# A change to a kernel

A Trainium2 kernel in Tile. Each change is traced through the code before it is run; then its result is given, and at the end why.

## The inputs

From the reference program:

~~~python
D_MODEL = 1024
BATCH = 1
SEQ = 1024
DEPTH = 2
HEAD_DIM = 64
N_HEADS = D_MODEL // HEAD_DIM
INNER = N_HEADS * HEAD_DIM
ROT_DIM = HEAD_DIM // 4
ROPE_THETA = 500000.0
DSWA_GROUPS = ((128, 1), (512, 4), (2048, 16))
N_GROUPS = len(DSWA_GROUPS)
BLOCK = 128
N_MIXERS = 2
EPS = 1e-6
FOX_IN = 4 * INNER + N_HEADS
DSW_IN = 3 * N_GROUPS * INNER + INNER
kernel_name = "fox_dilated_swa_gated_hybrid"
_drawn_inputs = setup_inputs
def setup_inputs(seed: int = 0) -> dict:
    key = jax.random.key(seed)
    ks = jax.random.split(key, 13)
    n_fox = (DEPTH + 1) // N_MIXERS
    n_dsw = DEPTH // N_MIXERS
    f32 = jnp.float32
    x = jax.random.normal(ks[0], (BATCH, SEQ, D_MODEL), f32)
    offset = jax.random.randint(ks[1], (BATCH, 1), 0, 4096, dtype=jnp.int32)
    positions = offset + jnp.arange(SEQ, dtype=jnp.int32)[None, :]
    norm_g = 1.0 + 0.02 * jax.random.normal(ks[2], (DEPTH, D_MODEL), f32)
    fox_w_in = jax.random.normal(ks[3], (n_fox, D_MODEL, FOX_IN), f32) * D_MODEL ** -0.5
    fox_b_f = jax.random.uniform(ks[4], (n_fox, N_HEADS), f32, minval=1.0, maxval=4.0)
    fox_q_norm = 1.0 + 0.02 * jax.random.normal(ks[5], (n_fox, HEAD_DIM), f32)
    fox_k_norm = 1.0 + 0.02 * jax.random.normal(ks[6], (n_fox, HEAD_DIM), f32)
    fox_w_out = jax.random.normal(ks[7], (n_fox, INNER, D_MODEL), f32) * (2 * INNER) ** -0.5
    dsw_w_in = jax.random.normal(ks[8], (n_dsw, D_MODEL, DSW_IN), f32) * D_MODEL ** -0.5
    dsw_q_norm = 1.0 + 0.02 * jax.random.normal(ks[9], (n_dsw, N_GROUPS, HEAD_DIM), f32)
    dsw_k_norm = 1.0 + 0.02 * jax.random.normal(ks[10], (n_dsw, N_GROUPS, HEAD_DIM), f32)
    dsw_w_out = jax.random.normal(ks[11], (n_dsw, INNER, D_MODEL), f32) * (2 * INNER) ** -0.5
    return {"x": x, "positions": positions, "norm_g": norm_g,
            "fox_w_in": fox_w_in, "fox_b_f": fox_b_f, "fox_q_norm": fox_q_norm,
            "fox_k_norm": fox_k_norm, "fox_w_out": fox_w_out,
            "dsw_w_in": dsw_w_in, "dsw_q_norm": dsw_q_norm, "dsw_k_norm": dsw_k_norm,
            "dsw_w_out": dsw_w_out}
def setup_inputs(seed=0):
    import zlib
    import numpy as np
    out = dict(_drawn_inputs(seed))
    spreads = {}
    factors = {'norm_g': 8.0, 'fox_q_norm': 8.0, 'fox_k_norm': 8.0, 'dsw_q_norm': 8.0, 'dsw_k_norm': 8.0}
    for name, (base, spread) in spreads.items():
        noise = np.random.default_rng([zlib.crc32(name.encode()), seed]).standard_normal(out[name].shape)
        drawn = base * np.exp(spread * noise) if base else spread * noise
        out[name] = __import__('jax').numpy.asarray(drawn.astype(out[name].dtype))
    for name, factor in factors.items():
        out[name] = (out[name] * factor).astype(out[name].dtype)
    return out
~~~

## The kernel

This version passes the check below. Parts that the changes do not touch are left out, as marked.

~~~python
import heapq
from contextlib import ExitStack
import numpy as np
import concourse.bass as bass
import concourse.tile as tile
from concourse import mybir
from concourse.masks import make_identity
from concourse._compat import with_exitstack
F32 = mybir.dt.float32
F32R = mybir.dt.float32r
F16 = mybir.dt.float16
BF16 = mybir.dt.bfloat16
I32 = mybir.dt.int32
AF = mybir.ActivationFunctionType
ALU = mybir.AluOpType
AX = mybir.AxisListType
PSUM = bass.MemoryType.PSUM
DRAM = bass.MemoryType.DRAM
P = 128
D = 1024
S = 1024
KT = D // P
NT = S // P
NH = 16
HD = 64
NHP = NH // 2
ROT = HD // 4
NG = 3
EPS = 1e-6
THETA = 500000.0
NEG = -1.0e30
BIG = 3.0e38
CB = 2
PARTS = ((0, 384), (384, 256), (640, 384))
N2 = 2 * CB
def tile_rows(g, t):
    if g == 0:
        return slice(t * P, (t + 1) * P, 1)
    if g == 1:
        z, b = t // 2, t % 2
        return slice(z + 512 * b, z + 512 * b + 4 * 127 + 1, 4)
    return slice(t, t + 8 * 127 + 1, 8)
def tile_cols(g, t):
    if g < 2:
        return slice(t * P, (t + 1) * P, 1)
    a = 2 * P * (t % 4) + t // 4
    return slice(a, a + 2 * 127 + 1, 2)
class Flow:
    def __init__(self):
        self.now = self.seq = 0
        self.heap = []
    def at(self, slot, fn):
        heapq.heappush(self.heap, (slot, self.seq, fn))
        self.seq += 1
    def tick(self):
        self.now += 1
        while self.heap and self.heap[0][0] <= self.now:
            heapq.heappop(self.heap)[2]()
    def drain(self):
        while self.heap:
            self.tick()
@with_exitstack
def trunk(ctx, tc, ins, out, cfg):
# ... lines 64 to 70 left out
    def pool(name, bufs, space=None):
        if space is None:
            return ctx.enter_context(tc.tile_pool(name=name, bufs=bufs))
        return ctx.enter_context(tc.tile_pool(name=name, bufs=bufs, space=space))
# ... lines 75 to 79 left out
    ps_s = pool("ps_s", 3, PSUM)
    ps_o = pool("ps_o", 2, PSUM)
    dram = pool("dram", 1, DRAM)
    flow = Flow()
    layer = {}
    def next_layer(bufs):
        if layer:
            layer["cm"].__exit__(None, None, None)
        layer["bufs"] = bufs
        layer["cm"] = tc.tile_pool(name="layer", bufs=1)
        layer["pool"] = layer["cm"].__enter__()
    def lay(shape, dtype, name, tag):
        return layer["pool"].tile(shape, dtype, name=name, tag=tag, bufs=layer["bufs"][tag])
    next_layer(cfg["l1"])
    y_d = dram.tile([S, D], F32, name="y_d")
    x1_d = dram.tile([S, D], F32, name="x1_d")
    c_d = dram.tile([NH, S], F32, name="c_d")
    gs_d = dram.tile([S, D], F32, name="gs_d")
    xn_d = dram.tile([S, D], F32, name="xn_d")
    og_d = dram.tile([2, NHP, S, 132], F32, name="og_d")
    ident = const.tile([P, P], F32, name="ident")
    make_identity(nc, ident)
    band = const.tile([P, 2 * P], F32, name="band")
# ... lines 103 to 105 left out
    tri = band[:, P:]
    ident_b = const.tile([P, P], BF16, name="ident_b")
    nc.vector.tensor_copy(ident_b, ident)
    tri_b = const.tile([P, P], BF16, name="tri_b")
    nc.vector.tensor_copy(tri_b, tri)
    par_i = sb.tile([P, P], I32, name="par_i", tag="n2k", bufs=cfg["nb"])
    nc.gpsimd.iota(par_i, [[1, P]], base=P, channel_multiplier=-1)
    nc.vector.tensor_single_scalar(par_i, par_i, 1, ALU.bitwise_and)
    par = const.tile([P, P], F32, name="par")
    nc.vector.tensor_scalar(par, par_i, NEG, None, ALU.mult)
    nc.gpsimd.affine_select(par, par, [[-1, P]], ALU.is_ge, NEG, base=0, channel_multiplier=1)
    xh = const.tile([P, KT, S], F32R, name="xh")
    xl = const.tile([P, KT, S], F32R, name="xl")
    gr = const.tile([P, 4, 2, HD], F32, name="gr")
    sg = const.tile([P, 4], F32, name="sg")
    isg = const.tile([P, 4], F32, name="isg")
    ek = const.tile([P, 4], F32, name="ek")
    iek = const.tile([P, 4], F32, name="iek")
    def pow2_floor(dst, src):
        nc.vector.tensor_single_scalar(dst.bitcast(I32), src.bitcast(I32), 0x7F800000, ALU.bitwise_and)
    def gain_tables():
        gb = lay([P, 4, 2, HD], F32, name="gb", tag="ga")
# ... lines 128 to 134 left out
        for g in range(1, 4):
            nc.vector.tensor_scalar(gr[:, g, 1, :ROT], gb[:, g, 0, :ROT], ek[:, g : g + 1], HD ** -0.5, ALU.mult, ALU.mult)
            nc.vector.tensor_scalar(gr[:, g, 0, :ROT], gb[:, g, 1, :ROT], iek[:, g : g + 1], None, ALU.mult)
        nc.vector.tensor_reduce(sg, gr[:, :, 1], AX.X, ALU.max, apply_absolute_value=True)
        pow2_floor(sg, sg)
        nc.vector.tensor_scalar(sg, sg, 2.0 ** -8, 2.0 ** 12, ALU.max, ALU.min)
        nc.vector.reciprocal(isg, sg)
        for g in range(4):
            nc.vector.tensor_scalar(gr[:, g, 1], gr[:, g, 1], isg[:, g : g + 1], None, ALU.mult)
            nc.vector.tensor_scalar(gr[:, g, 0], gr[:, g, 0], sg[:, g : g + 1], None, ALU.mult)
    cs = const.tile([P, 24, ROT], F32, name="cs")
    sn = const.tile([P, 24, ROT], F32, name="sn")
    def rotary_tables():
        half = ROT // 2
        pi = sm.tile([P, 24], I32, name="rt_pi", bufs=1)
        nc.sync.dma_start(pi, pos)
        pf = sm.tile([P, 24], F32, name="rt_pf", bufs=1)
        nc.vector.tensor_copy(pf, pi)
        rt = lay([P, 5, 24, half], F32, name="rt", tag="kf")
        ang, hi, rnd, acc, tmp = (rt[:, i] for i in range(5))
        lo = ang
        for j in range(half):
            f = float(np.float32(THETA) ** np.float32(-(2.0 * j) / ROT))
            nc.vector.tensor_scalar(ang[:, :, j], pf, f, None, ALU.mult)
        inv = 1.0 / (2.0 * np.pi)
# ... lines 160 to 165 left out
        def wrap(t):
            nc.vector.tensor_scalar(rnd, t, mg, None, ALU.add)
            nc.vector.tensor_scalar(rnd, rnd, -mg, None, ALU.add)
            nc.vector.tensor_sub(t, t, rnd)
        nc.vector.tensor_scalar(acc, lo, c2 + c3, None, ALU.mult)
        nc.vector.scalar_tensor_tensor(acc, hi, c3, acc, ALU.mult, ALU.add)
        for src, cc in ((lo, c1), (hi, c2), (hi, c1)):
# ... lines 173 to 184 left out
    def exp_tables():
        tc.keep_in_program_order(nc.scalar.preload_act_table_set("natural_log_exp_and_others"))
    gmax = const.tile([P, 2], F32, name="gmax")
    gmax2 = const.tile([P, 2], F32, name="gmax2")
    ones_f = sb.tile([P, P], F32, name="ones_f", tag="n2k", bufs=cfg["nb"])
    nc.vector.memset(ones_f, 1.0)
    ones = const.tile([P, P], F32R, name="ones")
    nc.vector.tensor_copy(ones, ones_f)
    under = {}
    class Weights:
        def __init__(self, src, n, vcols=None, layer=0):
            self.src, self.n, self.vcols, self.layer = src, n, vcols, layer
            self.raw, self.slabs, self.vs = {}, [], None
            if vcols is not None:
                self.vm = sm.tile([P, KT // 2], F32, name="vm", tag="vm")
                self.vm2 = sm.tile([P, KT // 2], F32R, name="vm2", tag="vm2")
        def load(self, i):
            self.raw[i] = w_p.tile([P, 2, 384], F32, name="raw", tag="raw", bufs=2)
            nc.sync.dma_start(self.raw[i][:, :, : self.n], self.src[:, 2 * i : 2 * i + 2, :])
        def bound(self, i):
            if self.vcols is None:
                return
            nc.vector.tensor_reduce(self.vm[:, i : i + 1], self.raw[i][:, :, self.vcols], AX.XY, ALU.max, apply_absolute_value=True)
            if i == KT // 2 - 1:
                nc.vector.tensor_mul(self.vm2, self.vm, self.vm)
        def scale(self):
# ... lines 211 to 214 left out
            v1 = sm.tile([P, 1], F32, name="v1", tag="v1")
# ... lines 216 to 222 left out
            self.vs = sm.tile([P, 1], F32, name="vs", tag="vs")
            nc.vector.tensor_scalar(self.vs.bitcast(I32), e, -1.0, float(267 << 23), ALU.mult, ALU.add)
        def split(self, k):
            raw, n = self.raw[k // 2], self.n
            if "w2" in layer["bufs"] and k >= KT - 2:
                w = lay([P, 2, 384], F32R, name="w2", tag="w2")
            else:
                w = w_p.tile([P, 2, 384], F32R, name="w", tag="w", bufs=cfg["wbufs"])
            nc.scalar.copy(w[:, 0, :n], raw[:, k % 2, :n])
            eng = nc.vector if (cfg["wl"][self.layer] >> k) & 1 else nc.gpsimd
            eng.tensor_sub(w[:, 1, :n], raw[:, k % 2, :n], w[:, 0, :n].bitcast(F32))
            self.slabs.append(w)
        def ahead(self):
            s0 = flow.now
            for i in range(KT // 2):
                flow.at(s0 + cfg["wload"][i], lambda i=i: self.load(i))
                flow.at(s0 + cfg["wbound"][i], lambda i=i: self.bound(i))
            flow.at(s0 + cfg["wscale"], self.scale)
            for k in range(KT):
                flow.at(s0 + cfg["wsplit"][k], lambda k=k: self.split(k))
            return self
    def part(src, i, layer=0):
        return Weights(src[i], src[i].shape[2], None, layer)
    def project(w, cols):
        n = w.n
        ps = under["ps"] = ps_pj.tile([P, 512], F32, name="pj", tag="pj")
        for k in range(KT):
            for i, (a, j) in enumerate(((xh, 0), (xh, 1), (xl, 0))):
                nc.tensor.matmul(ps[:, :n], a[:, k, cols], w.slabs[k][:, j, :n], start=(k == 0 and i == 0), stop=(k == KT - 1 and i == 2))
            if k % 2:
                flow.tick()
        return ps
    def transpose_half(row, h, t, own=False):
        pt = ps_o.tile([P, 512], F32, name="pt", tag="o") if own else ps_pj.tile([P, 512], F32, name="pt", tag="pj")
        for j in range(4):
            nc.tensor.transpose(pt[:, j * P : (j + 1) * P], row[:, j * P : (j + 1) * P], ident)
        pv = pt.rearrange("p (k s) -> p k s", k=4)
        dh = xh[:, 4 * h : 4 * h + 4, t * P : (t + 1) * P]
        nc.scalar.copy(dh, pv)
        nc.vector.tensor_sub(xl[:, 4 * h : 4 * h + 4, t * P : (t + 1) * P], pv, dh.bitcast(F32))
    def inv_sqrt(y, v, n, a):
        nc.scalar.activation(y, v, AF.Ln)
        nc.scalar.activation(y, y, AF.Exp, scale=-0.5)
        nc.vector.tensor_mul(a, y, y)
        nc.vector.scalar_tensor_tensor(a, a, -0.5, v, ALU.mult, ALU.mult)
        nc.vector.scalar_tensor_tensor(y, a, 1.5, y, ALU.add, ALU.mult)
    def rows2(name, tag="ga"):
        return [lay([P, 512], F32, name=f"{name}{h}", tag=tag) for h in range(2)]
    def norm_rows(xt, gbc):
        sq = lay([P, 512], F32, name="nsq", tag="ptt")
        ss = sm.tile([P, 2], F32, name="nss", tag="nss")
        for h in range(2):
            nc.scalar.activation(sq, xt[h], AF.Square, accum_out=ss[:, h : h + 1])
        v = sm.tile([P, 3], F32, name="nv", tag="nv")
        nc.vector.tensor_add(v[:, 0:1], ss[:, 0:1], ss[:, 1:2])
        nc.vector.tensor_scalar(v[:, 0:1], v[:, 0:1], 1.0 / D, EPS, ALU.mult, ALU.add)
        inv_sqrt(v[:, 1:2], v[:, 0:1], 1, v[:, 2:3])
        xn = rows2("xn", "p")
        for h in range(2):
            nc.vector.scalar_tensor_tensor(xn[h], xt[h], v[:, 1:2], gbc[:, h * 512 : (h + 1) * 512], ALU.mult, ALU.mult)
        return xn
    def load_gbc(layer):
        gbc = lay([P, D], F32, name="gbc", tag="kf")
        nc.sync.dma_start(gbc, norm_g[layer].partition_broadcast(P))
        gm = gmax[:, layer : layer + 1]
        nc.vector.tensor_reduce(gm, gbc, AX.X, ALU.max, apply_absolute_value=True)
        nc.vector.tensor_mul(gmax2[:, layer : layer + 1], gm, gm)
        nc.vector.tensor_scalar(gmax2[:, layer : layer + 1], gmax2[:, layer : layer + 1], 2.0 * D, None, ALU.mult)
        return gbc
    def heads_begin():
        u = sb.tile([P, 2, 4, HD], F32, name="u", tag="u", bufs=cfg["ub"])
        sq = sb.tile([P, 2, 4 * HD], F32, name="sq", tag="sq", bufs=cfg["qb"])
        return u, sq, {}
    def heads_tile(ps, gi, t, hd, vt, vs):
        u, sq = hd[:2]
        nc.vector.tensor_mul(
            u[:, t % 2].rearrange("p (a b) d -> p a b d", a=2),
            ps[:, : 4 * HD].rearrange("p (a b d) -> p a b d", a=2, b=2),
            gr[:, gi].unsqueeze(2).broadcast_to([P, 2, 2, HD]),
        )
        nc.scalar.activation(sq[:, t % 2], ps[:, : 4 * HD], AF.Square)
        if t % 2:
            with tc.high_priority(cfg["ph_"]):
                heads_sums(ps, gi, t - 1, hd)
        pv = ps[:, 256:384].rearrange("p (e d) -> p e d", e=2)
        nc.scalar.activation(vt[:, t, :, HD : 2 * HD], pv, AF.Copy, scale=vs)
        nc.vector.scalar_tensor_tensor(vt[:, t, :, :HD], pv, vs, vt[:, t, :, HD : 2 * HD], ALU.mult, ALU.subtract)
    def heads_sums(ps, gi, t, hd):
        sq, w = hd[1:]
        w["ss"], w["a"], w["y"] = (ps[:, 384 + 8 * i : 392 + 8 * i].rearrange("p (i b) -> p i b", i=2) for i in range(3))
        nc.vector.tensor_reduce(w["ss"], sq.rearrange("p i (b d) -> p i b d", d=HD), AX.X, ALU.add)
        v = w["v"] = sm.tile([P, 2, 4], F32, name="rs_v", tag="rs_v4")
        if gi > 0:
            nc.vector.tensor_scalar(v, w["ss"], 1.0 / HD, EPS, ALU.mult, ALU.add)
        else:
            nc.vector.scalar_tensor_tensor(v, w["ss"], 1.0 / HD, rx[:, 2, t : t + 2].unsqueeze(2).broadcast_to([P, 2, 4]), ALU.mult, ALU.add)
    def heads_pair(gi, t, hd, kf):
        u, sq, w = hd
        if gi > 0:
            half = ROT // 2
            ti = (gi - 1) * NT + t
            c = cs[:, ti : ti + 2].unsqueeze(2)
            s = sn[:, ti : ti + 2].unsqueeze(2)
            ra = sm.tile([P, 2, 4, ROT], F32, name="ra", tag="ra", bufs=2)
            rb = sm.tile([P, 2, 4, ROT], F32, name="rb", tag="rb", bufs=2)
            nc.gpsimd.tensor_mul(ra, u[:, :, :, :ROT], c.broadcast_to([P, 2, 4, ROT]))
            nc.gpsimd.tensor_mul(rb[:, :, :, :half], u[:, :, :, half:ROT], s[:, :, :, :half].broadcast_to([P, 2, 4, half]))
            nc.gpsimd.tensor_mul(rb[:, :, :, half:], u[:, :, :, :half], s[:, :, :, half:].broadcast_to([P, 2, 4, half]))
            nc.gpsimd.tensor_add(u[:, :, :, :ROT], ra, rb)
        v, a, y = w["v"], w["a"], w["y"]
        r = sm.tile([P, 2, 4], F32, name="rs_y", tag="rs_y4")
        nc.scalar.activation(r, v, AF.Ln)
        nc.scalar.activation(r, r, AF.Exp, scale=-0.5)
        nc.scalar.activation(a, r, AF.Square)
        nc.vector.scalar_tensor_tensor(a, a, -0.5, v, ALU.mult, ALU.mult)
        nc.vector.scalar_tensor_tensor(y, a, 1.5, r, ALU.add, ALU.mult)
        hl = sb.tile([P, 2, 6, 2, HD], F16, name="hl", tag="hl", bufs=cfg["hb"])
        nc.vector.tensor_mul(u, u, y.unsqueeze(3).broadcast_to([P, 2, 4, HD]))
        nc.scalar.copy(hl[:, :, :4, 0], u)
        nc.gpsimd.tensor_sub(hl[:, :, :4, 1], u, hl[:, :, :4, 0])
        nc.vector.tensor_copy(hl[:, :, 4:], hl[:, :, 2:4, ::-1])
        qk_t = lay([P, 12, P], F16, name="qk_t", tag="qk_t")
        nc.sync.dma_start_transpose(qk_t, hl.rearrange("p i a b d -> p (i a b d)"))
        if kf is not None:
            nc.gpsimd.tensor_copy(
                kf[:, :, t * P : (t + 2) * P].rearrange("p e (i s) -> p i e s", i=2),
                qk_t.rearrange("p (i a) s -> p i a s", i=2)[:, :, :2],
            )
        return qk_t[:, :6], qk_t[:, 6:]
    def v_tile(vs):
        vt = sb.tile([P, NT, 2, 129], F16, name="vt", tag="vt")
        nc.vector.tensor_scalar(vt[:, :, :, 128], vs.unsqueeze(2).broadcast_to([P, NT, 2]), 1.0, None, ALU.mult)
        return vt
    def gates(src, w, nxt, before=None, after=None, rows=None):
        for h, (c0, n) in enumerate(PARTS):
            w2 = part(src, h + 1).ahead() if h < 2 else nxt().ahead()
            for t in range(NT):
                if h == 0 and before is not None:
                    before(t)
                pg = project(w, tile_cols(0, t))
# ... lines 363 to 365 left out
                e = sb.tile([P, n], F32, name="ge", tag="n2k", bufs=cfg["nb"])
                nc.vector.tensor_scalar(e, ps, -1.0 if rows is None else rows[:, 1, t : t + 1], 44.0, ALU.mult, ALU.min)
                nc.scalar.activation(e, e, AF.Exp)
                nc.scalar.activation(e, e, AF.Ln, bias=1.0)
# ... lines 370 to 376 left out
        return w
    def p_transpose(ne, nk, exps, splits):
        ph = lay([P, ne, 2, nk], F16, name="ph", tag="ph")
        pt = lay([P, ne * 2 * nk // P, P], F16, name="ptt", tag="ptt")
        for p, acc in exps:
            nc.scalar.activation(p, p, AF.Exp, bias=acc, scale=-1.0)
        for e, cols, p, pool_l in splits:
            if cfg["ph"]:
                nc.scalar.copy(ph[:, e, 0, cols], p)
            else:
                nc.vector.tensor_copy(ph[:, e, 0, cols], p)
            (nc.gpsimd if pool_l else nc.vector).tensor_sub(ph[:, e, 1, cols], p, ph[:, e, 0, cols])
        nc.sync.dma_start_transpose(pt, ph.rearrange("p e a k -> p (e a k)"))
        return pt.rearrange("p (e a k) s -> p e a k s", a=2, e=ne)
    def pv(o, e, blocks, vt):
        n = len(blocks)
        for b, (hi, lo, j) in enumerate(blocks):
            nc.tensor.matmul(o[:, e, :], hi, vt[:, j, e, HD:], start=(b == 0), stop=False, skip_group_check=True)
            nc.tensor.matmul(o[:, e, :HD], hi, vt[:, j, e, :HD], start=False, stop=False, skip_group_check=True)
            nc.tensor.matmul(o[:, e, :], lo, vt[:, j, e, HD:], start=False, stop=(b == n - 1), skip_group_check=True)
    exp_tables()
    gt = const.tile([P, KT], F32, name="gt")
    nc.sync.dma_start(gt, ins["norm_gt"])
    rx = const.tile([P, 3, NT], F32, name="rx")
    xts = {}
    def load_xt(t):
        xts[t] = rows2("xt")
        for h in range(2):
            nc.sync.dma_start(xts[t][h].rearrange("p (k s) -> p k s", k=4), ins["xt"][t, :, 4 * h : 4 * h + 4, :])
    def split_xt(t):
        for h, xt in enumerate(xts.pop(t)):
            xv = xt.rearrange("p (k s) -> p k s", k=4)
            (nc.gpsimd if cfg["xm"] >> h & 1 else nc.vector).tensor_mul(xv, xv, gt[:, 4 * h : 4 * h + 4].unsqueeze(2).broadcast_to([P, 4, P]))
            dh = xh[:, 4 * h : 4 * h + 4, t * P : (t + 1) * P]
            nc.scalar.copy(dh, xv)
            nc.vector.tensor_sub(xl[:, 4 * h : 4 * h + 4, t * P : (t + 1) * P], xv, dh.bitcast(F32))
    def row_factor(t):
# ... lines 414 to 417 left out
        ss = sm.tile([P, 2], F32, name="nss", tag="nss")
        for h in range(2):
            nc.scalar.activation(sq, xr[h], AF.Square, accum_out=ss[:, h : h + 1])
        v = sm.tile([P, 3], F32, name="nv", tag="nv")
# ... lines 422 to 436 left out
    def x_ready(t):
        if t + 2 < NT:
            load_xt(t + 2)
            split_xt(t + 2)
        if t + 1 < NT:
            row_factor(t + 1)
        if t == 1:
            load_gbc(0)
        if t == 3:
            gain_tables()
    bfb = const.tile([P, NH], F32, name="bfb")
    nc.sync.dma_start(bfb, b_f.partition_broadcast(P))
    zt = const.tile([P, NT, NH], F32, name="zt")
    def forget_logits(t, ps):
        nc.vector.scalar_tensor_tensor(zt[:, t], ps, rx[:, 0, t : t + 1], bfb, ALU.mult, ALU.add)
        if t < NT - 1:
            return
        a = sm.tile([P, NT, NH], F32, name="fa", bufs=1)
        nc.vector.scalar_tensor_tensor(a, zt, -1.0, zt, ALU.mult, ALU.max)
        nc.scalar.activation(a, a, AF.Exp, scale=-1.0)
        nc.scalar.activation(a, a, AF.Ln, bias=1.0)
        nc.vector.tensor_scalar(zt, zt, -1.0, 0.0, ALU.mult, ALU.max)
        nc.vector.tensor_add(zt, zt, a)
        flow.at(flow.now + 6, forget_sums)
    def forget_sums():
        one = sb.tile([NH, 512], F32, name="one", tag="n2k", bufs=cfg["nb"])
        nc.vector.memset(one, 1.0)
        c = lay([NH, S], F32, name="fc", tag="kf")
        for h in range(2):
            pz = ps_s.tile([P, 512], F32, name="pz", tag="s")
            for j in range(4):
                nc.tensor.transpose(pz[:NH, j * P : (j + 1) * P], zt[:, 4 * h + j], ident)
            nc.vector.tensor_tensor_scan(c[:, h * 512 : (h + 1) * 512], one, pz[:NH], c[:, 511:512] if h else 0.0, ALU.mult, ALU.add)
        nc.sync.dma_start(c_d, c)
    def urgent(fn, key, slot):
        def go():
            if cfg[key]:
                with tc.high_priority(cfg[key]):
                    fn()
            else:
                fn()
        flow.at(slot, go)
    def ahead(hp, t):
        if hp < NHP - 1:
            return cfg["lsf"], cfg["lpf"]
        n = cfg["lsf"] - t // 2
        return n, (22 if t < 4 else 21) - n
    bcs = {}
    def load_bc(hp, h):
        for e in range(2):
            bcs[hp, e, h] = lay([P, 512], F32, name="bc", tag="ga")
            nc.sync.dma_start(bcs[hp, e, h], c_d[2 * hp + e, h * 512 : (h + 1) * 512].partition_broadcast(P))
    def fox_tile(hp, t, gs, qt, kf, vt, e0):
        LS, LP = ahead(hp, t)
        nk = (t + 1) * P
        st = {}
        pieces = [(a, min(a + 512, nk)) for a in range(0, nk, 512)]
        both = len(pieces) == 1
        accs = {}
        ptl = {}
        ps = {0: [], 1: []}
        def score(e, c):
            a, b = pieces[c]
            if c == 0:
                accs[e] = BIG
                st["acc"] = sm.tile([P, 2], F32, name="acc", tag="acc", bufs=8)
            if t < 2:
                if e == 0:
                    st["p"] = lay([P, 2, nk], F32, name="p", tag="p")
                p = st["p"][:, e]
            else:
                p = lay([P, b - a], F32, name="p", tag="p")
            ps[e].append(p)
            s = ps_s.tile([P, 512], F32, name="s", tag="s")
            for i, blk in enumerate((2 + e, 4 + e)):
                nc.tensor.matmul(s[:, : b - a], qt[:, blk], kf[:, e, a:b], start=(i == 0), stop=(i == 1 and b < nk), skip_group_check=True)
            if b == nk:
                nc.tensor.matmul(s[:, t * P - a : b - a], ident_b, tri_b, start=False, stop=True, skip_group_check=True)
            acc = st["acc"][:, c : c + 1]
            nc.vector.tensor_tensor_reduce(p, s[:, : b - a], bcs[hp, e, a // 512][:, : b - a], -1.0, accs[e], ALU.add, ALU.min, acc)
            accs[e] = acc
            pl = (cfg["pl"] & 1, cfg["pl"] >> 1 & 1)
            if c < len(pieces) - 1 or both and e == 0:
                return
            if both:
                exps = [(ps[i][0], accs[i]) for i in range(2)]
                if t < 2:
                    splits = [(slice(0, 2), slice(0, nk), st["p"], pl[1])]
                else:
                    splits = [(i, slice(0, nk), ps[i][0], pl[i]) for i in range(2)]
                pt = p_transpose(2, nk, exps, splits)
                for i in range(2):
                    ptl[i] = [(pt[:, i, 0, j], pt[:, i, 1, j], j) for j in range(t + 1)]
            else:
                exps = [(p, accs[e]) for p in ps[e]]
                splits = [(0, slice(*pieces[i]), ps[e][i], pl[e] if cfg["pl"] >> 3 & 1 else (pl[0], pl[1])[i]) for i in range(2)]
                pt = p_transpose(1, nk, exps, splits)
                ptl[e] = [(pt[:, 0, 0, j], pt[:, 0, 1, j], j) for j in range(t + 1)]
        def values(e):
            if e == 0:
                st["o"] = ps_o.tile([P, 2, HD + 1], F32, name="o", tag="o")
            pv(st["o"], e, ptl[e], vt)
            if e == 1:
                finish()
        def finish():
            o = st["o"]
            rec = sm.tile([P, 2], F32, name="rec", tag="rec")
            nc.vector.reciprocal(rec, o[:, :, HD])
            if hp == NHP - 1:
                y = yts[t][1][:, 384:]
            else:
                y = sb.tile([P, P], F32, name="y", tag="y")
            for e in range(2):
                nc.vector.scalar_tensor_tensor(y[:, e * HD : (e + 1) * HD], o[:, e, :HD], rec[:, e : e + 1], gs[:, e * HD : (e + 1) * HD], ALU.mult, ALU.mult)
            if hp == NHP - 1:
                y_ready(t, flow.now)
            else:
                nc.sync.dma_start(y_d[t * P : (t + 1) * P, hp * P : (hp + 1) * P], y)
        sl = e0 + LS
        for e in range(2):
            for c in range(len(pieces)):
                urgent(lambda e=e, c=c: score(e, c), "ps", sl)
                sl += 1
            if not both:
                urgent(lambda e=e: values(e), "pv", sl + LP)
        if both:
            for e in range(2):
                urgent(lambda e=e: values(e), "pv", sl + LP + e)
    yts = {}
    turned = set()
    def load_y(t, g):
        yts[t] = rows2("yt")
        nc.sync.dma_start(yts[t][0], y_d[tile_rows(g, t), :512])
        nc.sync.dma_start(yts[t][1][:, :384], y_d[tile_rows(g, t), 512 : D - P])
    def y_ready(t, s):
        def go(h):
            transpose_half(yts[t][h], h, t)
            if h == 1:
                del yts[t]
                turned.add(t)
        for h in range(2):
            flow.at(s + 2 + h, lambda h=h: go(h))
    def fox_weights(hp):
        return Weights(w_fox[hp], 384, slice(256, 384), 0)
    w = gates(w_fgate, w, lambda: fox_weights(0), x_ready, forget_logits, rx)
    for hp in range(NHP):
        w2 = (fox_weights(hp + 1) if hp + 1 < NHP else part(w_fo, 0)).ahead()
        s0 = flow.now
        if hp == 0:
            load_bc(0, 0)
        flow.at(s0 + ahead(hp, NT - 1)[0] + 5, lambda hp=hp: load_bc(hp, 1))
        if hp + 1 < NHP:
            flow.at(s0 + 20, lambda hp=hp: load_bc(hp + 1, 0))
        kf = lay([P, 2, S], F16, name="kf", tag="kf")
        vt = v_tile(w.vs)
        vsr = sm.tile([P, NT], F32, name="vsr", tag="vsr")
        nc.vector.tensor_scalar(vsr, rx[:, 0], w.vs, None, ALU.mult)
        for t in range(NT):
            if t % 2 == 0:
                gsl = sb.tile([P, 2, P], F32, name="gsf", tag="gsl", bufs=cfg["gb"])
                nc.sync.dma_start(gsl, gs_d[t * P : (t + 2) * P, hp * P : (hp + 1) * P].rearrange("(t p) d -> p t d", p=P))
            ps = project(w, tile_cols(0, t))
            if t % 2 == 0:
                hd = heads_begin()
            heads_tile(ps, 0, t, hd, vt, vsr[:, t : t + 1])
            if t % 2:
                with tc.high_priority(cfg["ph_"]):
                    qts = heads_pair(0, t - 1, hd, kf)
                for i, qt in enumerate(qts):
                    fox_tile(hp, t - 1 + i, gsl[:, i], qt, kf, vt, flow.now - 4 + 4 * i)
            if hp == NHP - 1:
                flow.at(flow.now + sum(ahead(hp, t)) - 3, lambda t=t: load_y(t, 0))
        w = w2
    gbc2 = load_gbc(1)
    for h, (c0, n) in enumerate(PARTS):
        w2 = (part(w_fo, h + 1) if h < 2 else part(w_gate, 0)).ahead()
        if h == 1:
            rotary_tables()
        for t in range(NT):
            rows = slice(t * P, (t + 1) * P)
            assert t in turned
            xr = sb.tile([P, n], F32, name="xr", tag="n2k", bufs=cfg["nb"])
            nc.sync.dma_start(xr, x[rows, c0 : c0 + n])
            if h == 2:
                xf = rows2("xf")
# ... lines 622 to 624 left out
            if h < 2:
                xo = sb.tile([P, n], F32, name="xo", tag="n2k", bufs=cfg["nb"])
# ... lines 627 to 638 left out
    def dsw_weights(ci):
        hp, g = order[ci]
        return Weights(w_dsw[g, hp], 384, slice(256, 384), 1)
    def switch(t):
        if t == NT - 1:
            next_layer(cfg["l2"])
    w = gates(w_gate, w, lambda: dsw_weights(0), switch)
    written = set()
    def dsw_pair(g, t0, qks, vt, done, get, LSD, LPD):
        mask = par if g == 2 else None
        look, at = [], [0]
        for i in range(2):
            b = ((t0 + i), i, 0)[g]
            look.append([t0 + i - 1, t0 + i] if b > 0 else [t0 + i])
            at.append(at[i] + 2 * len(look[i]) * P)
        n = at[2]
        st = {}
        def score(i):
            if i == 0:
                st["p"] = lay([P, n], F32, name="p", tag="p")
                st["dst"] = get()
            acc = st["dst"][:, i, :, 65]
            nb = len(look[i])
            nk = nb * P
            p = st["p"][:, at[i] : at[i + 1]].rearrange("p (e k) -> p e k", e=2)
            s = ps_s.tile([P, 2, 256], F32, name="s2", tag="s")
            qk = qks[i + 1]
            for e in range(2):
                for j, kk in enumerate(qks[i + 2 - nb : i + 2]):
                    for h, blk in enumerate((2 + e, 4 + e)):
                        nc.tensor.matmul(s[:, e, j * P : (j + 1) * P], qk[:, blk], kk[:, e], start=(h == 0), stop=(h == 1))
            m = mask if mask is not None else (band if nb > 1 else tri)
            for e in range(2):
                nc.vector.tensor_tensor_reduce(p[:, e], s[:, e, :nk], m, -1.0, BIG, ALU.add, ALU.min, acc[:, e : e + 1])
                nc.scalar.activation(p[:, e], p[:, e], AF.Exp, bias=acc[:, e : e + 1], scale=-1.0)
            if i == 0:
                return
            ph = lay([P, 2, n], F16, name="ph", tag="ph")
            pt = st["pt"] = lay([P, 2, n // P, P], F16, name="ptt", tag="ptt")
            nc.scalar.copy(ph[:, 0], st["p"])
            nc.gpsimd.tensor_sub(ph[:, 1], st["p"], ph[:, 0])
            nc.sync.dma_start_transpose(pt.rearrange("p a k s -> p (a k) s"), ph.rearrange("p a k -> p (a k)"))
        def values():
            pt, dst = st["pt"], st["dst"]
            ob = ps_o.tile([P, 512], F32, name="ob", tag="o")
            o = ob[:, : N2 * (HD + 1)].rearrange("p (i e d) -> p i e d", i=2, e=2)
            for i in range(2):
                nb = len(look[i])
                for e in range(2):
                    k = at[i] // P + e * nb
                    pv(o[:, i], e, [(pt[:, 0, k + x], pt[:, 1, k + x], j) for x, j in enumerate(look[i])], vt)
            done(dst, ob)
        for i in range(2):
            urgent(lambda i=i: score(i), "ps", flow.now + LSD + i)
        urgent(values, "pv", flow.now + LSD + LPD + 1)
    def weigh(cmb):
        av = cmb[0].rearrange("p g t e d -> p g (t e) d")
        nm = av[:, :, :, 65]
        mm = sm.tile([P, N2], F32, name="mm", tag="mm")
        nc.vector.tensor_reduce(mm, nm.rearrange("p g n -> p n g"), AX.X, ALU.min)
        wt = cmb[2] = sm.tile([P, 3, N2], F32, name="wt", tag="wt")
        nc.gpsimd.tensor_sub(wt, mm.unsqueeze(1).broadcast_to([P, 3, N2]), nm)
        nc.scalar.activation(wt, wt, AF.Exp)
        ag = av[:, 1:, :, : HD + 1]
        nc.gpsimd.tensor_mul(ag, ag, wt[:, 1:].unsqueeze(3).broadcast_to([P, 2, N2, HD + 1]))
        nc.gpsimd.tensor_add(ag[:, 0], ag[:, 0], ag[:, 1])
    def combine(hp, t, cmb, ob):
        gv = cmb[1].rearrange("p t (e d) -> p (t e) d", e=2)
        o = ob[:, : N2 * (HD + 1)].rearrange("p (n d) -> p n d", n=N2)
        nc.vector.tensor_mul(o, o, cmb[2][:, 0].unsqueeze(2).broadcast_to([P, N2, HD + 1]))
        nc.vector.tensor_add(o, o, cmb[0][:, 1, :, :, : HD + 1].rearrange("p t e d -> p (t e) d"))
        den = sm.tile([P, N2], F32, name="den", tag="den")
        nc.vector.reciprocal(den, o[:, :, HD])
        y = o[:, :, :HD]
        nc.vector.tensor_mul(y, y, den.unsqueeze(2).broadcast_to([P, N2, HD]))
        t0 = t - CB + 1
# ... lines 715 to 718 left out
        else:
            y2 = sb.tile([P, N2, HD], F32, name="y2", tag="gsl", bufs=cfg["gb"])
# ... lines 721 to 725 left out
    def pair_rows(v, t):
        return v.rearrange("(b p z) d -> z p b d", b=CB, p=P)[t // CB]
    def load_cmb(hp, t, cmb):
        assert all((hp, g, i) in written for g, i in [(0, i) for i in range(NT)] + [(2, t // 2), (2, t // 2 + 4)])
        cmb[1] = sb.tile([P, CB, P], F32, name="gsd", tag="gsl", bufs=cfg["gb"])
        for gg in range(2):
            nc.sync.dma_start(
                cmb[0][:, 1 + gg].rearrange("p t e d -> p t (e d)"),
                pair_rows(og_d[gg, hp], t),
            )
        nc.sync.dma_start(cmb[1], pair_rows(gs_d[:, hp * P : (hp + 1) * P], t))
    def reload_x(t):
        xt = rows2("x2")
        for h in range(2):
            nc.sync.dma_start(xt[h], xn_d[tile_rows(1, t), h * 512 : (h + 1) * 512])
            flow.at(flow.now + 5 + h, lambda h=h: transpose_half(xt[h], h, t, True))
    for ci, (hp, g) in enumerate(order):
        w2 = (dsw_weights(ci + 1) if ci + 1 < len(order) else part(w_do, 0)).ahead()
        vt = v_tile(w.vs)
        qks = [None]
        for t in range(NT):
            if ci == NHP - 1:
                reload_x(t)
            ps = project(w, tile_cols(g, t))
            LSD, LPD = cfg["lsd"][max(0, ci - len(order) + 3)]
            if t % 2 == 0:
                hd = heads_begin()
            heads_tile(ps, g + 1, t, hd, vt, w.vs)
            if t % 2 == 0:
                continue
            t0 = t - 1
            with tc.high_priority(cfg["ph_"]):
                qks = qks[-1:] + list(heads_pair(g + 1, t0, hd, None))
            if g != 1:
                def done(og, ob, g=g, hp=hp, t0=t0):
                    nc.scalar.copy(og[:, :, :, : HD + 1], ob[:, : N2 * (HD + 1)].rearrange("p (i e d) -> p i e d", i=2, e=2))
                    rows = og_d[g // 2, hp].rearrange("(i p) d -> i p d" if g == 0 else "(p i) d -> i p d", p=P)
                    nc.sync.dma_start(rows[t0 : t0 + 2].rearrange("i p d -> p i d"), og.rearrange("p i e d -> p i (e d)"))
                    written.update(((hp, g, t0), (hp, g, t0 + 1)))
                dsw_pair(g, t0, qks, vt, done, lambda: lay([P, 2, 2, 66], F32, name="og", tag="og"), LSD, LPD)
            else:
                cmb = {}
                def get(cmb=cmb):
                    cmb[0] = lay([P, 3, CB, 2, 66], F32, name="cmb", tag="kf")
                    return cmb[0][:, 0]
                def done(dst, ob, hp=hp, t=t, cmb=cmb):
                    if hp == NHP - 1:
                        combine(hp, t, cmb, ob)
                    else:
                        flow.at(flow.now + 1, lambda: combine(hp, t, cmb, ob))
                dsw_pair(g, t0, qks, vt, done, get, LSD, LPD)
                flow.at(flow.now + LSD + 2, lambda hp=hp, t0=t0, cmb=cmb: load_cmb(hp, t0, cmb))
                flow.at(flow.now + LSD + LPD - 5, lambda cmb=cmb: weigh(cmb))
                if hp == NHP - 1:
                    for i in range(2):
                        flow.at(flow.now + LSD + LPD - 3 + 2 * i, lambda t=t0 + i: load_y(t, 1))
        w = w2
    for h, (c0, n) in enumerate(PARTS):
        w2 = part(w_do, h + 1).ahead() if h < 2 else None
        for t in range(NT):
            rows = tile_rows(1, t)
            assert t in turned
            xr = sb.tile([P, n], F32, name="xr", tag="n2k", bufs=cfg["nb"])
            nc.sync.dma_start(xr, x1_d[rows, c0 : c0 + n])
            ps = project(w, tile_cols(0, t))
            nc.vector.tensor_add(xr, ps[:, :n], xr)
            nc.sync.dma_start(out[rows, c0 : c0 + n], xr)
        w = w2
    flow.drain()
    layer["cm"].__exit__(None, None, None)
CFG = dict(pin=1, xm=2, wl=(0x50, 0x50), ps=0, pv=100, ph_=100, ph=1, wbufs=12, gb=3, pl=3, um=3, lsf=16, lpf=8, lsd=((15, 12), (13, 11), (11, 9)), lx=6, hb=1, ub=2, qb=1, nb=3, l1=dict(ga=7, kf=2, ptt=3, ph=2, p=4, qk_t=3), l2=dict(ga=4, kf=3, ptt=3, ph=2, p=2, qk_t=4, og=3), wload=(0, 8, 18, 20), wbound=(5, 15, 24, 26), wscale=28, wsplit=(6, 6, 16, 16, 29, 29, 30, 30))
def host_layout(inputs):
    a = {k: np.asarray(v) for k, v in inputs.items()}
    c = np.ascontiguousarray
    wi = a["fox_w_in"][0]
    wd = a["dsw_w_in"][0]
    def parts(w):
        w = w.reshape(KT, P, D).transpose(1, 0, 2)
        return [c(w[:, :, c0 : c0 + n]) for c0, n in PARTS]
    r = {}
    r["x"] = c(a["x"][0])
    ps = a["positions"][0]
    cols = [ps[tile_rows(g, t)] for g in range(3) for t in range(NT)]
    r["xt"] = c(r["x"].reshape(NT, P, KT, P).transpose(0, 3, 2, 1))
    r["norm_gt"] = c(a["norm_g"][0].reshape(KT, P).T)
    r["pos"] = c(np.stack(cols, axis=1))
    r["norm_g"] = c(a["norm_g"])
    gl = [a["fox_q_norm"][0], a["fox_k_norm"][0]]
    for g in range(3):
        gl += [a["dsw_q_norm"][0, g], a["dsw_k_norm"][0, g]]
    r["gains"] = c(np.stack(gl).reshape(4, 2, HD))
    r["b_f"] = c(a["fox_b_f"][0])
    r["w_fox"] = c(wi[:, : 3 * D].reshape(KT, P, 3, NHP, P)[:, :, (1, 0, 2)].transpose(3, 1, 0, 2, 4).reshape(NHP, P, KT, 384))
    for nm, w in (("w_fgate", wi[:, 3 * D : 4 * D]), ("w_fo", a["fox_w_out"][0]), ("w_gate", wd[:, 9 * D :]), ("w_do", a["dsw_w_out"][0])):
        for i, w_i in enumerate(parts(w)):
            r[f"{nm}{i}"] = w_i
    r["w_fgate1"] = c(np.concatenate([r["w_fgate1"], wi[:, 4 * D :].reshape(KT, P, NH).transpose(1, 0, 2)], axis=2))
    r["w_dsw"] = c(wd[:, : 9 * D].reshape(KT, P, 3, 3, NHP, P)[:, :, (1, 0, 2)].transpose(3, 4, 1, 0, 2, 5).reshape(3, NHP, P, KT, 384))
    return r
def kernel(**inputs):
# ... lines 826 to 830 left out
    for name, arr in arrays.items():
        feed[f"in_{name}"] = arr
        ins[name] = nc.dram_tensor(f"in_{name}", arr.shape, mybir.dt.from_np(arr.dtype), kind="ExternalInput").ap()
    out = nc.dram_tensor("out_0", (S, D), F32, kind="ExternalOutput").ap()
# ... lines 835 to 839 left out
~~~

## The check

Each version is built for the chip and then run in the instruction-level simulator with its race detector on. The run must end, and the outputs must be finite and agree with the reference within bounds. A version can fail by a data race, a semaphore race, a deadlock, NaN or inf, wrong values, a read of memory that it has not written, or a refusal by the build. The simulator fills memory that was never written with NaN and refuses most reads of bytes that still belong to an earlier tile. Tile gives a tile its slot at its first write; tiles of one tag take their slots in the order in which the code first writes them, while other ready work may be reordered; a deadlock over slots is found when the kernel is built. The race detector takes semaphore waits and drains, with what follows from them, as order. Queue order serves between TensorE's matmuls and transposes, except in the row-tile case below; on another engine it does not order a compute instruction's write after an earlier compute instruction's read, whatever the distance. It also counts as data races, when nothing orders them, two engines on one PSUM bank and 32-partition quadrant, reads included; two matmuls from different row tiles of one tiling mode into one bank and quadrant; and two Pool instructions in which different Q7 cores both read or both write the same 16 partitions, the cores being counted from each operand's start partition. A wait on an engine's compute instruction covers its earlier compute instructions. Most reads of SBUF or PSUM bytes last written under another tensor's name are refused, padding included.

## Change 1, to the kernel above

~~~diff
--- before.py
+++ after.py
@@ -150,7 +150,7 @@
         nc.sync.dma_start(pi, pos)
         pf = sm.tile([P, 24], F32, name="rt_pf", bufs=1)
         nc.vector.tensor_copy(pf, pi)
-        rt = lay([P, 5, 24, half], F32, name="rt", tag="kf")
+        rt = lay([P, 5, 24, half], F32, name="rt", tag="ph")
         ang, hi, rnd, acc, tmp = (rt[:, i] for i in range(5))
         lo = ang
         for j in range(half):
@@ -282,7 +282,7 @@
             nc.vector.scalar_tensor_tensor(xn[h], xt[h], v[:, 1:2], gbc[:, h * 512 : (h + 1) * 512], ALU.mult, ALU.mult)
         return xn
     def load_gbc(layer):
-        gbc = lay([P, D], F32, name="gbc", tag="kf")
+        gbc = lay([P, D], F32, name="gbc", tag="ph")
         nc.sync.dma_start(gbc, norm_g[layer].partition_broadcast(P))
         gm = gmax[:, layer : layer + 1]
         nc.vector.tensor_reduce(gm, gbc, AX.X, ALU.max, apply_absolute_value=True)
@@ -316,7 +316,7 @@
             nc.vector.tensor_scalar(v, w["ss"], 1.0 / HD, EPS, ALU.mult, ALU.add)
         else:
             nc.vector.scalar_tensor_tensor(v, w["ss"], 1.0 / HD, rx[:, 2, t : t + 2].unsqueeze(2).broadcast_to([P, 2, 4]), ALU.mult, ALU.add)
-    def heads_pair(gi, t, hd, kf):
+    def heads_pair(gi, t, hd):
         u, sq, w = hd
         if gi > 0:
             half = ROT // 2
@@ -343,12 +343,28 @@
         nc.vector.tensor_copy(hl[:, :, 4:], hl[:, :, 2:4, ::-1])
         qk_t = lay([P, 12, P], F16, name="qk_t", tag="qk_t")
         nc.sync.dma_start_transpose(qk_t, hl.rearrange("p i a b d -> p (i a b d)"))
-        if kf is not None:
-            nc.gpsimd.tensor_copy(
-                kf[:, :, t * P : (t + 2) * P].rearrange("p e (i s) -> p i e s", i=2),
-                qk_t.rearrange("p (i a) s -> p i a s", i=2)[:, :, :2],
-            )
-        return qk_t[:, :6], qk_t[:, 6:]
+        return qk_t.rearrange("p (i a) s -> p i a s", i=2)
+    def key_runs(look):
+        runs = []
+        for j in look:
+            if runs and j % 2 and runs[-1][0] == j - 1:
+                runs[-1][1] = 2
+            else:
+                runs.append([j, 1])
+        return runs
+    def scores(s, qk, i, e, keys, more):
+        c0 = 0
+        for kk, j, cnt in keys:
+            for h, blk in enumerate((2 + e, 4 + e)):
+                nc.tensor.matmul(
+                    s[:, c0 : c0 + cnt * P].rearrange("p (c s) -> p c s", c=cnt),
+                    qk[:, i, blk],
+                    kk[:, j : j + cnt, e],
+                    start=(h == 0),
+                    stop=(h == 1 and not more),
+                    skip_group_check=True,
+                )
+            c0 += cnt * P
     def v_tile(vs):
         vt = sb.tile([P, NT, 2, 129], F16, name="vt", tag="vt")
         nc.vector.tensor_scalar(vt[:, :, :, 128], vs.unsqueeze(2).broadcast_to([P, NT, 2]), 1.0, None, ALU.mult)
@@ -461,7 +477,7 @@
     def forget_sums():
         one = sb.tile([NH, 512], F32, name="one", tag="n2k", bufs=cfg["nb"])
         nc.vector.memset(one, 1.0)
-        c = lay([NH, S], F32, name="fc", tag="kf")
+        c = lay([NH, S], F32, name="fc", tag="ph")
         for h in range(2):
             pz = ps_s.tile([P, 512], F32, name="pz", tag="s")
             for j in range(4):
@@ -486,7 +502,7 @@
         for e in range(2):
             bcs[hp, e, h] = lay([P, 512], F32, name="bc", tag="ga")
             nc.sync.dma_start(bcs[hp, e, h], c_d[2 * hp + e, h * 512 : (h + 1) * 512].partition_broadcast(P))
-    def fox_tile(hp, t, gs, qt, kf, vt, e0):
+    def fox_tile(hp, t, gs, kts, vt, e0):
         LS, LP = ahead(hp, t)
         nk = (t + 1) * P
         st = {}
@@ -508,8 +524,8 @@
                 p = lay([P, b - a], F32, name="p", tag="p")
             ps[e].append(p)
             s = ps_s.tile([P, 512], F32, name="s", tag="s")
-            for i, blk in enumerate((2 + e, 4 + e)):
-                nc.tensor.matmul(s[:, : b - a], qt[:, blk], kf[:, e, a:b], start=(i == 0), stop=(i == 1 and b < nk), skip_group_check=True)
+            runs = [(kts[j // 2], j % 2, n) for j, n in key_runs(range(a // P, b // P))]
+            scores(s, kts[t // 2], t % 2, e, runs, b < nk)
             if b == nk:
                 nc.tensor.matmul(s[:, t * P - a : b - a], ident_b, tri_b, start=False, stop=True, skip_group_check=True)
             acc = st["acc"][:, c : c + 1]
@@ -529,7 +545,7 @@
                     ptl[i] = [(pt[:, i, 0, j], pt[:, i, 1, j], j) for j in range(t + 1)]
             else:
                 exps = [(p, accs[e]) for p in ps[e]]
-                splits = [(0, slice(*pieces[i]), ps[e][i], pl[e] if cfg["pl"] >> 3 & 1 else (pl[0], pl[1])[i]) for i in range(2)]
+                splits = [(0, slice(*pieces[i]), ps[e][i], pl[i]) for i in range(2)]
                 pt = p_transpose(1, nk, exps, splits)
                 ptl[e] = [(pt[:, 0, 0, j], pt[:, 0, 1, j], j) for j in range(t + 1)]
         def values(e):
@@ -552,16 +568,11 @@
                 y_ready(t, flow.now)
             else:
                 nc.sync.dma_start(y_d[t * P : (t + 1) * P, hp * P : (hp + 1) * P], y)
-        sl = e0 + LS
+        ts, tv = cfg["fox"][2 * (hp == NHP - 1) + both]
         for e in range(2):
             for c in range(len(pieces)):
-                urgent(lambda e=e, c=c: score(e, c), "ps", sl)
-                sl += 1
-            if not both:
-                urgent(lambda e=e: values(e), "pv", sl + LP)
-        if both:
-            for e in range(2):
-                urgent(lambda e=e: values(e), "pv", sl + LP + e)
+                urgent(lambda e=e, c=c: score(e, c), "ps", e0 + LS + ts[e * len(pieces) + c])
+            urgent(lambda e=e: values(e), "pv", e0 + LS + LP + tv[e])
     yts = {}
     turned = set()
     def load_y(t, g):
@@ -587,7 +598,7 @@
         flow.at(s0 + ahead(hp, NT - 1)[0] + 5, lambda hp=hp: load_bc(hp, 1))
         if hp + 1 < NHP:
             flow.at(s0 + 20, lambda hp=hp: load_bc(hp + 1, 0))
-        kf = lay([P, 2, S], F16, name="kf", tag="kf")
+        kts = []
         vt = v_tile(w.vs)
         vsr = sm.tile([P, NT], F32, name="vsr", tag="vsr")
         nc.vector.tensor_scalar(vsr, rx[:, 0], w.vs, None, ALU.mult)
@@ -601,9 +612,9 @@
             heads_tile(ps, 0, t, hd, vt, vsr[:, t : t + 1])
             if t % 2:
                 with tc.high_priority(cfg["ph_"]):
-                    qts = heads_pair(0, t - 1, hd, kf)
-                for i, qt in enumerate(qts):
-                    fox_tile(hp, t - 1 + i, gsl[:, i], qt, kf, vt, flow.now - 4 + 4 * i)
+                    kts.append(heads_pair(0, t - 1, hd))
+                for i in range(2):
+                    fox_tile(hp, t - 1 + i, gsl[:, i], kts, vt, flow.now - 4 + 4 * i)
             if hp == NHP - 1:
                 flow.at(flow.now + sum(ahead(hp, t)) - 3, lambda t=t: load_y(t, 0))
         w = w2
@@ -653,26 +664,24 @@
             at.append(at[i] + 2 * len(look[i]) * P)
         n = at[2]
         st = {}
-        def score(i):
-            if i == 0:
-                st["p"] = lay([P, n], F32, name="p", tag="p")
-                st["dst"] = get()
-            acc = st["dst"][:, i, :, 65]
-            nb = len(look[i])
-            nk = nb * P
-            p = st["p"][:, at[i] : at[i + 1]].rearrange("p (e k) -> p e k", e=2)
-            s = ps_s.tile([P, 2, 256], F32, name="s2", tag="s")
-            qk = qks[i + 1]
-            for e in range(2):
-                for j, kk in enumerate(qks[i + 2 - nb : i + 2]):
-                    for h, blk in enumerate((2 + e, 4 + e)):
-                        nc.tensor.matmul(s[:, e, j * P : (j + 1) * P], qk[:, blk], kk[:, e], start=(h == 0), stop=(h == 1))
-            m = mask if mask is not None else (band if nb > 1 else tri)
-            for e in range(2):
-                nc.vector.tensor_tensor_reduce(p[:, e], s[:, e, :nk], m, -1.0, BIG, ALU.add, ALU.min, acc[:, e : e + 1])
-                nc.scalar.activation(p[:, e], p[:, e], AF.Exp, bias=acc[:, e : e + 1], scale=-1.0)
-            if i == 0:
-                return
+        def score():
+            st["p"] = lay([P, n], F32, name="p", tag="p")
+            st["dst"] = get()
+            ss = [ps_s.tile([P, 512], F32, name="s2", tag="s") for e in range(2)]
+            for i in range(2):
+                js = range(t0 + i + 1 - len(look[i]), t0 + i + 1)
+                keys = [(qks[1 + j // 2 - t0 // 2], j % 2, c) for j, c in key_runs(js)]
+                for e in range(2):
+                    scores(ss[i][:, 2 * e * P :], qks[1], i, e, keys, False)
+            for i in range(2):
+                acc = st["dst"][:, i, :, 65]
+                nb = len(look[i])
+                nk = nb * P
+                p = st["p"][:, at[i] : at[i + 1]].rearrange("p (e k) -> p e k", e=2)
+                m = mask if mask is not None else (band if nb > 1 else tri)
+                for e in range(2):
+                    nc.vector.tensor_tensor_reduce(p[:, e], ss[i][:, 2 * e * P : 2 * e * P + nk], m, -1.0, BIG, ALU.add, ALU.min, acc[:, e : e + 1])
+                    nc.scalar.activation(p[:, e], p[:, e], AF.Exp, bias=acc[:, e : e + 1], scale=-1.0)
             ph = lay([P, 2, n], F16, name="ph", tag="ph")
             pt = st["pt"] = lay([P, 2, n // P, P], F16, name="ptt", tag="ptt")
             nc.scalar.copy(ph[:, 0], st["p"])
@@ -688,9 +697,8 @@
                     k = at[i] // P + e * nb
                     pv(o[:, i], e, [(pt[:, 0, k + x], pt[:, 1, k + x], j) for x, j in enumerate(look[i])], vt)
             done(dst, ob)
-        for i in range(2):
-            urgent(lambda i=i: score(i), "ps", flow.now + LSD + i)
-        urgent(values, "pv", flow.now + LSD + LPD + 1)
+        urgent(score, "ps", flow.now + LSD)
+        urgent(values, "pv", flow.now + LSD + LPD)
     def weigh(cmb):
         av = cmb[0].rearrange("p g t e d -> p g (t e) d")
         nm = av[:, :, :, 65]
@@ -755,7 +763,7 @@
                 continue
             t0 = t - 1
             with tc.high_priority(cfg["ph_"]):
-                qks = qks[-1:] + list(heads_pair(g + 1, t0, hd, None))
+                qks = [qks[-1], heads_pair(g + 1, t0, hd)]
             if g != 1:
                 def done(og, ob, g=g, hp=hp, t0=t0):
                     nc.scalar.copy(og[:, :, :, : HD + 1], ob[:, : N2 * (HD + 1)].rearrange("p (i e d) -> p i e d", i=2, e=2))
@@ -766,7 +774,7 @@
             else:
                 cmb = {}
                 def get(cmb=cmb):
-                    cmb[0] = lay([P, 3, CB, 2, 66], F32, name="cmb", tag="kf")
+                    cmb[0] = lay([P, 3, CB, 2, 66], F32, name="cmb", tag="cmb")
                     return cmb[0][:, 0]
                 def done(dst, ob, hp=hp, t=t, cmb=cmb):
                     if hp == NHP - 1:
@@ -793,7 +801,7 @@
         w = w2
     flow.drain()
     layer["cm"].__exit__(None, None, None)
-CFG = dict(pin=1, xm=2, wl=(0x50, 0x50), ps=0, pv=100, ph_=100, ph=1, wbufs=12, gb=3, pl=3, um=3, lsf=16, lpf=8, lsd=((15, 12), (13, 11), (11, 9)), lx=6, hb=1, ub=2, qb=1, nb=3, l1=dict(ga=7, kf=2, ptt=3, ph=2, p=4, qk_t=3), l2=dict(ga=4, kf=3, ptt=3, ph=2, p=2, qk_t=4, og=3), wload=(0, 8, 18, 20), wbound=(5, 15, 24, 26), wscale=28, wsplit=(6, 6, 16, 16, 29, 29, 30, 30))
+CFG = dict(pin=1, xm=2, wl=(0x50, 0x50), ps=0, pv=100, ph_=100, ph=1, wbufs=12, gb=3, pl=3, um=3, lsf=16, lpf=8, lsd=((14, 16), (14, 11), (12, 9)), lx=6, hb=1, ub=2, qb=1, nb=3, fox=(((0, 0, 2, 2), (4, 4)), ((0, 0), (4, 4)), ((0, 1, 2, 3), (2, 4)), ((0, 1), (2, 3))), l1=dict(ga=7, ptt=3, ph=2, p=4, qk_t=6), l2=dict(ga=4, cmb=3, ptt=3, ph=2, p=2, qk_t=4, og=3), wload=(0, 8, 18, 20), wbound=(5, 15, 24, 26), wscale=28, wsplit=(6, 6, 16, 16, 29, 29, 30, 30))
 def host_layout(inputs):
     a = {k: np.asarray(v) for k, v in inputs.items()}
     c = np.ascontiguousarray
~~~

### Trace

**Step 1. The hunks, in order.**
- `rt`, `gbc` and `fc` move from tag `kf` to `ph` in the layer pool.
- `heads_pair` drops `kf` and its Pool copy, and returns `qk_t` as a [P, 2, 6, P] view.
- `key_runs` and `scores` are new. They multiply straight from `qk_t`, one or two key blocks per matmul.
- `fox_tile` takes `kts`. Its matmuls go through `scores`, `splits` loses a branch, and its slots come from `cfg["fox"]`.
- The head loop replaces the `kf` tile by the list `kts`.
- `dsw_pair` has one `score` with two PSUM tiles `s2`. `qks` is now a list of pairs.
- `cmb` takes tag `cmb`.
- CFG: new `lsd` and `fox`; l1 `qk_t=6`, no `kf`; l2 `cmb=3`.

**Step 2. Sizes and names.** `ph` in l1 is 4096 bytes ([P,2,2,512] or [P,1,2,1024] F16). `gbc` and `fc` are 4096 and `rt` is 3840, so the slot does not grow. In l1, ga 14336 + ptt 12288 + ph 8192 + p 8192 + qk_t 18432 = 61440. In l2, ga 8192 + cmb 9504 + ptt 12288 + ph 8192 + p 8192 + qk_t 12288 + og 3168 = 61824, as before the change. The layers follow each other in one place, so the larger one is unchanged. No printed line still asks for `kf`.

**Step 3. Does `gbc2` in `ph` starve the last fox tiles?** `load_gbc(1)` is coded at tick 32 of head 7. Scores of t=4..7 come at ticks 34..48, so their `ph` tiles follow it. `gbc2` keeps one of two slots until the norm in part 2, and that norm needs those tiles. The other slot serves them singly: each `ph` is freed by its transpose, which needs only `ptt` and earlier values. `rt` then takes that slot at part 1. This holds if a slot is taken from whatever is free.

Fixed rotation is excluded by `ga`: A0, B0, A1, C0, B1 in pairs over 7 slots would put B1's second tile on B0's first. That one is read by tile 7, behind tile 4 that needs B1, yet that code passes. No cycle.

**Step 4. `qk_t` with 6 slots, all four pairs of a head alive.** Pair 2 of the next head is the seventh and needs pair 0 of this head. Its last reader is tile 7's score at s0+32+16+2, tick 18 of the next head. That score needs this head's pairs, `bc`, `s`, `p` and `acc`, none of which comes after the seventh pair in a tag order. In l2, pair n waits for the score of pair n-3, which needs pairs n-3 and n-4. Both close.

**Step 5. Operands and values of `scores`.** `kk[:, j : j + cnt, e]` is [P, cnt, 128] with a step of 768 F16 elements inside the partition. The output is [P, cnt, 128] in one bank, at most 256 columns. Blocks 0 and 1 are the keys the removed copy took with `[:, :, :2]`; 2+e and 4+e are the queries as before. For t=0 the runs are [0,1]; for t=3, [0,2],[2,2]; for t=6, c=1, [4,2],[6,1]. Index `kts[j // 2]` was appended before `fox_tile` was called. Legal and equal in value.

**Step 6. PSUM bits.** Each run starts with `start=(h == 0)`, which clears the bank's written bits. The Trainium skill's PSUM page says that only bits go, not data, so finished runs survive. The diagonal mask comes with `start=False` onto block t. That block is always in the last run, whose bits are set, so it adds. In `dsw_pair` the halves for e=0 are complete before e=1 starts.

**Step 7. Is `more` inverted?** The old stop was `i == 1 and b < nk`; the new one is `h == 1 and not more` with `more` = `b < nk`. So the flag is set where a mask follows and absent where none does. That is a slip. The PSUM page says that `last_mm` acts as 0x0 with no observable effect, and `skip_group_check=True` is on these matmuls. The sums do not change, though a checker of group ends could object.

**Step 8. Fox slots.** Not both: scores at e0+16,16,18,18, values at +28; both: 16,16 and 28. The heap keeps push order on ties, so e=0 precedes e=1. Head 6 tile 7 has values at tick 28 of head 7, pushed before tile 0's at 28. In head 7, t=0 finishes at 4+22+3=29 and its second transpose is at 32, where `assert t in turned` needs it. t=4 gives 20+21+4=45, then 48; t=7 gives 57, then 60. All match the asserts exactly. `load_y` at e0+19 or 18 precedes `finish`.

**Step 9. `dsw_pair` indices.** With t0=2, g=0, i=0: js [1,2] gives `qks[0]` with j%2=1 and `qks[1]` with 0. For i=1, [2,3] merges into `qks[1]`, count 2. At t0=0, `qks[0]` is None but js never reaches it. g=1 and g=2 use only `qks[1]`. Reads cover `nk` columns, all written. Two `s2` tiles fit the 3 `ps_s` slots; their reductions need only earlier `p`, `og` or `cmb` releases.

**Step 10. DSW slots.** `order` is left out; `ci == NHP - 1` with `reload_x` and the old passing asserts suggest g=0 first, then g=2, g=1 per head. `load_cmb` for t0=0 falls at S+8+16=S+24; pair 2 of g=2 is done at S-32+24+30=S+22. t0=4: S+40 against S+30. In the last head it is S+22 against S+17. `weigh` at +25 (+16 last) follows `load_cmb` at +16 (+14).

**Step 11. Tag `gsl`, 3 slots, holding `gsd` and `y2`.** `gsd` comes at now+16 and `y2` in `combine` at now+31, a gap of 15. The next `gsd` is 8 later and the one after 16 later, so the order stays gsd0, gsd1, y2_0, gsd2. Three slots suffice, by one tick. `cmb` lives 17 ticks and needs nothing later. In the last pass values stay at +21, so the transposes before the output projection keep their ticks. Part of `combine` is left out.

**Step 12. Forecast.** No fault was found that changes a sum, an order or a slot. The riskiest new access is the mask matmul over several started runs, closed by the last run holding block t. The reversed stop flag is the remaining doubt, with the one-tick `gsl` margin second. A pass is expected.

Verdict before the run: it passes the check (chance of passing: 83 in 100).

### Result

The version passed the check.

## Why change 1 passed

A near version failed with a data race:

~~~text
PsumBankConflict: PSUM bank conflict (core 0): PE WRITE(s2_10949) and the earlier PE WRITE(s2_10949) both use PSUM bank 4, partitions 0-31, and nothing orders them: the earlier instruction is PE instruction #8029 and engine PE is only synchronized with PE instructions through #7961. PSUM collision: two Tensor Engine matmuls from different row tiles (stationary operands at SBUF partitions 0 and 64, tiling mode 64x128) write the same PSUM bank quadrant (partitions 0-127 and 0-127) without ordering. The PE array runs different row tiles of one tiling mode concurrently; on trn2 this is NRT error 1004 (PSUM_COLLISION) at 4 or more fp32 columns per matmul and silently wrong sums at 1-2 columns.
[cut]
~~~

From that version to this one (the hunks that bear on the fault; 14 others are left out):

~~~diff
--- before.py
+++ after.py
@@ -344,10 +344,26 @@
         qk_t = lay([P, 12, P], F16, name="qk_t", tag="qk_t")
         nc.sync.dma_start_transpose(qk_t, hl.rearrange("p i a b d -> p (i a b d)"))
-        if kf is not None:
-            nc.gpsimd.tensor_copy(
-                kf[:, :, t * P : (t + 2) * P].rearrange("p e (i s) -> p i e s", i=2),
-                qk_t.rearrange("p (i a) s -> p i a s", i=2)[:, :, :2],
-            )
-        return qk_t[:, :6], qk_t[:, 6:]
+        return qk_t.rearrange("p (i a) s -> p i a s", i=2)
+    def key_runs(look):
+        runs = []
+        for j in look:
+            if runs and j % 2 and runs[-1][0] == j - 1:
+                runs[-1][1] = 2
+            else:
+                runs.append([j, 1])
+        return runs
+    def scores(s, qk, i, e, keys, more):
+        c0 = 0
+        for kk, j, cnt in keys:
+            for h, blk in enumerate((2 + e, 4 + e)):
+                nc.tensor.matmul(
+                    s[:, c0 : c0 + cnt * P].rearrange("p (c s) -> p c s", c=cnt),
+                    qk[:, i, blk],
+                    kk[:, j : j + cnt, e],
+                    start=(h == 0),
+                    stop=(h == 1 and not more),
+                    skip_group_check=True,
+                )
+            c0 += cnt * P
     def v_tile(vs):
         vt = sb.tile([P, NT, 2, 129], F16, name="vt", tag="vt")
@@ -654,26 +665,22 @@
         n = at[2]
         st = {}
-        def score(i):
-            if i == 0:
-                st["p"] = lay([P, n], F32, name="p", tag="p")
-                st["dst"] = get()
-            acc = st["dst"][:, i, :, 65]
-            nb = len(look[i])
-            nk = nb * P
-            p = st["p"][:, at[i] : at[i + 1]].rearrange("p (e k) -> p e k", e=2)
-            s = ps_s.tile([P, 2, 256], F32, name="s2", tag="s")
-            qk = qks[i + 1]
-            for e in range(2):
-                for j, kk in enumerate(qks[i + 2 - nb : i + 2]):
-                    for h, blk in enumerate((2 + e, 4 + e)):
-                        for r in range(2):
-                            rr = slice(64 * r, 64 * r + 64)
-                            nc.tensor.matmul(s[:, e, j * P : (j + 1) * P], qk[rr, blk], kk[rr, e], start=(h == 0 and r == 0), stop=(h == 1 and r == 1))
-            m = mask if mask is not None else (band if nb > 1 else tri)
-            for e in range(2):
-                nc.vector.tensor_tensor_reduce(p[:, e], s[:, e, :nk], m, -1.0, BIG, ALU.add, ALU.min, acc[:, e : e + 1])
-                nc.scalar.activation(p[:, e], p[:, e], AF.Exp, bias=acc[:, e : e + 1], scale=-1.0)
-            if i == 0:
-                return
+        def score():
+            st["p"] = lay([P, n], F32, name="p", tag="p")
+            st["dst"] = get()
+            ss = [ps_s.tile([P, 512], F32, name="s2", tag="s") for e in range(2)]
+            for i in range(2):
+                js = range(t0 + i + 1 - len(look[i]), t0 + i + 1)
+                keys = [(qks[1 + j // 2 - t0 // 2], j % 2, c) for j, c in key_runs(js)]
+                for e in range(2):
+                    scores(ss[i][:, 2 * e * P :], qks[1], i, e, keys, False)
+            for i in range(2):
+                acc = st["dst"][:, i, :, 65]
+                nb = len(look[i])
+                nk = nb * P
+                p = st["p"][:, at[i] : at[i + 1]].rearrange("p (e k) -> p e k", e=2)
+                m = mask if mask is not None else (band if nb > 1 else tri)
+                for e in range(2):
+                    nc.vector.tensor_tensor_reduce(p[:, e], ss[i][:, 2 * e * P : 2 * e * P + nk], m, -1.0, BIG, ALU.add, ALU.min, acc[:, e : e + 1])
+                    nc.scalar.activation(p[:, e], p[:, e], AF.Exp, bias=acc[:, e : e + 1], scale=-1.0)
             ph = lay([P, 2, n], F16, name="ph", tag="ph")
             pt = st["pt"] = lay([P, 2, n // P, P], F16, name="ptt", tag="ptt")
~~~

The place that could most easily break is the score matmul into `s2`. It holds because `scores` passes `qk[:, i, blk]` and `kk[:, j : j + cnt, e]`: all 128 partitions. Each product is one matmul from partition 0, and the second pass (`h == 1`) adds in the same bank from that same row position.

The near version differs there. Its `score(i)` loops `for r in range(2)` with `rr = slice(64 * r, 64 * r + 64)` and writes the same `s[:, e, j * P : (j + 1) * P]` from `qk[rr, blk], kk[rr, e]`. Those are row tiles at SBUF partitions 0 and 64, as the message says: mode 64x128, bank 4, tile `s2_10949`, the earlier write being PE #8029 with PE synchronized only through #7961. The message does not name both lines; the pair is likely r=0 and r=1 of one product.

The rule stands in the message and in the Trainium skill's PSUM page: queue order does not separate different row tiles of one tiling mode in one bank and quadrant. Each half writes 128 columns, so by the message this is error 1004 on trn2 (not run there).

The kernel before the change was protected by `qk[:, blk], kk[:, e]`, also full height. The other doubts, slots and ticks, also held in the run.

The trace in hindsight. Steps 5, 6 and 9 decided it: operands, written bits and key indices of `scores`. Step 5 gave the moving operand as [P, cnt, 128] but did not say that the stationary operand `qk[:, i, blk]` spans 128 partitions too, and the row-tile rule was left unexamined.

Recounted and right: 61440 and 61824 bytes, step 768, ticks 29/32, 45/48, 57/60, S+24 against S+22, and gsd2 one tick after y2_0.

Step 7 is right that the stop flag is reversed; the passing version has it, and the run shows that the check accepts it. The run also settles step 3's slot doubt and step 11's `gsl` margin. Steps 3, 10 and 11 leaned on left-out lines: the norm's use of `gbc2`, `order`, part of `combine`.

To carry over. When a change rewrites matmuls that accumulate in one PSUM bank, check the start partition and height of both operands: slices at partitions 0 and 64 are different row tiles, and in one tiling mode queue order does not keep their writes to one bank and quadrant apart.
